# A change to a kernel

A Trainium2 kernel in Tile. Each change is traced through the code before it is run; then its result is given, and at the end why.

## The inputs

From the reference program:

~~~python
D_MODEL = 1024
BATCH = 1
SEQ = 1024
DEPTH = 1
DEC_BATCH = 1
DEC_SEQ = 64
PAST_LEN = 512
CHUNK = 64
N_META = 16
HEAD_DIM = 64
D_ATT = D_MODEL // 2
D_CONV = D_MODEL - D_ATT
N_HEADS = D_ATT // HEAD_DIM
N_KV = 2
GROUP = N_HEADS // N_KV
KV_DIM = N_KV * HEAD_DIM
WINDOW = 128
BAND_CHUNKS = -(-WINDOW // CHUNK) + 1
CONV_W = 31
RMS_EPS = 1e-6
LN_EPS = 1e-5
ATTN_SCALE = HEAD_DIM ** -0.5
SPLIT_IDX = [D_ATT, D_ATT + KV_DIM, D_ATT + 2 * KV_DIM, 2 * D_ATT + 2 * KV_DIM,
             2 * D_ATT + 2 * KV_DIM + 2 * D_CONV]
D_IN = 2 * D_ATT + 2 * KV_DIM + 3 * D_CONV
kernel_name = "hymba_swa_sink_conformer_conv_stream_step"
_drawn_inputs = setup_inputs
def setup_inputs(seed: int = 0) -> dict:
    key = jax.random.key(seed)
    ks = jax.random.split(key, 18)
    rows = min(WINDOW, PAST_LEN)
    f32 = jnp.float32
    nrm = lambda k, shp: jax.random.normal(k, shp, f32)
    return {
        "x_prompt": nrm(ks[0], (BATCH, SEQ, D_MODEL)),
        "x_sample": nrm(ks[1], (DEC_BATCH, DEC_SEQ, D_MODEL)),
        "cache_k": nrm(ks[2], (DEPTH, DEC_BATCH, rows, N_KV, HEAD_DIM)),
        "cache_v": nrm(ks[3], (DEPTH, DEC_BATCH, rows, N_KV, HEAD_DIM)),
        "state_conv": 0.5 * nrm(ks[4], (DEPTH, DEC_BATCH, CONV_W - 1, D_CONV)),
        "meta_tokens": nrm(ks[5], (N_META, D_MODEL)),
        "g_pre": 1.0 + 0.05 * nrm(ks[6], (DEPTH, D_MODEL)),
        "w_in": nrm(ks[7], (DEPTH, D_MODEL, D_IN)) * D_MODEL ** -0.5,
        "sinks": 0.5 * nrm(ks[8], (DEPTH, N_HEADS)),
        "g_att": 1.0 + 0.05 * nrm(ks[9], (DEPTH, D_ATT)),
        "conv_w": nrm(ks[10], (DEPTH, CONV_W, D_CONV)) * CONV_W ** -0.5,
        "ln_g": 1.0 + 0.05 * nrm(ks[11], (DEPTH, D_CONV)),
        "ln_b": 0.02 * nrm(ks[12], (DEPTH, D_CONV)),
        "w_pw": nrm(ks[13], (DEPTH, D_CONV, D_CONV)) * D_CONV ** -0.5,
        "g_conv": 1.0 + 0.05 * nrm(ks[14], (DEPTH, D_CONV)),
        "w_out": nrm(ks[15], (DEPTH, D_ATT + D_CONV, D_MODEL)) * (D_ATT + D_CONV) ** -0.5,
        "g_post": 1.0 + 0.05 * nrm(ks[16], (DEPTH, D_MODEL)),
    }
def setup_inputs(seed=0):
    import zlib
    import numpy as np
    out = dict(_drawn_inputs(seed))
    spreads = {}
    factors = {'sinks': 8.0, 'ln_b': 5.586}
    for name, (base, spread) in spreads.items():
        noise = np.random.default_rng([zlib.crc32(name.encode()), seed]).standard_normal(out[name].shape)
        drawn = base * np.exp(spread * noise) if base else spread * noise
        out[name] = __import__('jax').numpy.asarray(drawn.astype(out[name].dtype))
    for name, factor in factors.items():
        out[name] = (out[name] * factor).astype(out[name].dtype)
    return out
~~~

## The kernel

This version passes the check below.

~~~python
from contextlib import ExitStack, contextmanager
import numpy as np
import concourse.bass as bass
import concourse.tile as tile
from concourse import mybir
from concourse.masks import make_identity
from concourse._compat import with_exitstack
F32 = mybir.dt.float32
F32R = mybir.dt.float32r
AF = mybir.ActivationFunctionType
ALU = mybir.AluOpType
P = 128
D = 1024
SEQ = 1024
DEC = 64
META = 16
NTOK = SEQ + DEC + META
NQ = SEQ + DEC
KT = D // P
HD = 64
NH = 8
W = 31
LEFT = W - 1
UW = LEFT + SEQ + LEFT + DEC
HW = UW - LEFT
SOFF = SEQ + LEFT
CH = ((0, 384), (384, 768), (768, NTOK))
LNC = ((0, 280), (280, 560), (560, 840), (840, HW))
LNR = ((0, 256), (256, 512), (512, 768), (768, HW))
NCHUNK = SEQ // HD
NKEY = 192 + META + 1
RMS_EPS = 1e-6
LN_EPS = 1e-5
QT, AT, BT, GAT, GBT = 0, 4, 8, 12, 16
KM, VM = 20, 21
@with_exitstack
def layer_kernel(ctx: ExitStack, tc: tile.TileContext, x, w_in, w_pw, w_out, vec, g_post,
                 bias_in, cache_kT, cache_k, cache_v, stateT,
                 y_p, y_s, nk_p, nv_p, nc_p, nk_s, nv_s, nc_s):
    nc = tc.nc
    @contextmanager
    def prio(p):
        old = tc.cur_priority
        tc.cur_priority = p
        yield
        tc.cur_priority = old
    keep = tc.keep_in_program_order
    def mm(*a, **k):
        return tc.keep_in_program_order(nc.tensor.matmul(*a, **k))
    def tp(*a, **k):
        return tc.keep_in_program_order(nc.tensor.transpose(*a, **k))
    const = ctx.enter_context(tc.tile_pool(name="const", bufs=1))
    bigp = ctx.enter_context(tc.tile_pool(name="bigp", bufs=1))
    wp = ctx.enter_context(tc.tile_pool(name="wp", bufs=2))
    m4 = ctx.enter_context(tc.tile_pool(name="m4", bufs=2))
    sm = ctx.enter_context(tc.tile_pool(name="sm", bufs=2))
    psum = ctx.enter_context(tc.tile_pool(name="psum", bufs=1, space=bass.MemoryType.PSUM))
    def ps_tile(tag, bufs, name):
        return psum.tile([P, 512], F32, tag=tag, bufs=bufs, name=name)
    def chunks(ap):
        return ap.rearrange("p (c q) -> p c q", q=HD)
    def mm_ps(name):
        return ps_tile("mm", 3, name)
    def slot(tag, name, shape=(P, 1152), dt=F32):
        return m4.tile(list(shape), dt, tag=tag, bufs=4 if tag == "B" else 2, name=name)
    URG = -100000
    ident = const.tile([P, P], F32, name="ident")
    make_identity(nc, ident)
    ones_m = const.tile([P, P], F32, name="ones_m")
    nc.vector.memset(ones_m, 1.0 / 512.0)
    mhalf = const.tile([P, 1], F32, name="mhalf")
    nc.vector.memset(mhalf, -0.5)
    warm = const.tile([P, 1], F32, name="warm")
    nc.scalar.activation(warm, mhalf, AF.Sigmoid)
    vt = const.tile([P, 28 + 4 * W], F32, name="vec_t")
    bias = const.tile([P, 4, NKEY], F32, name="bias")
    kw = [const.tile([P, NKEY], F32, name=f"kw{i}") for i in range(3)]
    vB = [const.tile([P, P], F32, name=f"vB{i}") for i in range(2)]
    vcache = const.tile([P, P], F32, name="vcache")
    kTb = sm.tile([P, NTOK], F32, tag="kT", bufs=1, name="kTb")
    vTb = sm.tile([P, NTOK], F32, tag="vT", bufs=1, name="vTb")
    qb = const.tile([P, NCHUNK + 1, 4, HD], F32, name="qb")
    H = const.tile([P, 4, HW], F32, name="H")
    sqc = const.tile([P, HW], F32, name="sqc")
    ra = const.tile([P, 9], F32, name="ra")
    rc = const.tile([P, 9], F32, name="rc")
    g_pre = vt[:, 0:8]
    g_ac = vt[:, 8:16]
    ln_g = vt[:, 16:20]
    ln_b = vt[:, 20:24]
    snk = vt[:, 24:28]
    def conv_w(i, j):
        return vt[:, 28 + i * W + j:29 + i * W + j]
    def load_w(src, name, dst=None, pin=False):
        raw = wp.tile([P, KT, P], F32, tag="wraw", bufs=2, name=f"wraw{name}")
        nc.sync.dma_start(raw, src.rearrange("p (k c) -> p k c", k=KT))
        hi, lo = dst or (wp.tile([P, KT, P], F32R, tag="whi", name=f"whi{name}"),
                         wp.tile([P, KT, P], F32R, tag="wlo", name=f"wlo{name}"))
        if pin is None:
            nc.vector.tensor_copy(hi, raw)
        else:
            (keep if pin else lambda i: i)(nc.scalar.activation(hi, raw, AF.Copy))
        nc.gpsimd.tensor_tensor(out=lo, in0=raw, in1=hi.bitcast(F32), op=ALU.subtract)
        return hi, lo
    def load_in(mi, pin=False):
        return load_w(w_in[mi], f"{mi}", pin=pin)
    def xrows(T):
        return P if T < 8 else NTOK - 8 * P
    xT = []
    xis = {}
    def load_x(T):
        r = xrows(T)
        xi = slot(("T", "P", "B")[T % 3], f"x{T}", (P, D))
        keep(nc.sync.dma_start(xi[:r], x[T * P:T * P + r]))
        xis[T] = xi
    def rstd_of(dst, ss, r, n):
        nc.vector.tensor_scalar(out=ss[:r, 0:1], in0=ss[:r, 0:1], scalar1=1.0 / n, scalar2=RMS_EPS,
                                op0=ALU.mult, op1=ALU.add)
        nc.gpsimd.tensor_tensor(out=dst[:r], in0=ss[:r, 0:1], in1=mhalf[:r], op=ALU.pow)
    def rstd_y(ss, r):
        nc.vector.tensor_tensor(out=ss[:r, 0:1], in0=ss[:r, 0:1], in1=ss[:r, 1:2], op=ALU.add)
        rstd_of(ss[:, 2:3], ss, r, D)
    def prep_stats(T):
        n = T // 3
        c0, c1 = CH[n]
        if T == 3 * n:
            xT.append(bigp.tile([P, KT, 2, c1 - c0], F32R, tag=f"big{n}", name=f"xT{n}"))
        r = xrows(T)
        ss = xss[T] = sm.tile([P, 2], F32, tag="ss", bufs=3, name=f"ss{T}")
        keep(nc.scalar.activation(vTb[:r, :D], xis[T][:r], AF.Square, accum_out=ss[:r, 0:1]))
    xss = {}
    def prep_scale(T):
        r = xrows(T)
        xi, ss = xis[T], xss[T]
        rstd_of(ss[:, 1:2], ss, r, D)
        keep(nc.vector.tensor_scalar(out=xi[:r], in0=xi[:r], scalar1=ss[:r, 1:2], scalar2=None,
                                     op0=ALU.mult))
    xbank = {}
    def xtr(n, k, Ts):
        if (n, k) not in xbank:
            xbank[n, k] = ps_tile("s" if k % 2 else "pt", 2, f"xps{n}_{k}")
        ps = xbank[n, k]
        for T in Ts:
            r = xrows(T)
            i = T - 3 * n
            tp(ps[:, i * P:i * P + r], xis[T][:r, k * P:(k + 1) * P], ident[:r, :r])
    def xev(n, k):
        w = CH[n][1] - CH[n][0]
        xt = xT[n]
        ps = xbank[n, k]
        keep(nc.scalar.activation(xt[:, k, 0, :], ps[:, :w], AF.Copy, scale=g_pre[:, k:k + 1]))
        keep(nc.vector.scalar_tensor_tensor(out=xt[:, k, 1, :], in0=ps[:, :w],
                                            scalar=g_pre[:, k:k + 1], in1=xt[:, k, 0, :].bitcast(F32),
                                            op0=ALU.mult, op1=ALU.subtract))
    KS = [(k, s) for k in range(KT) for s in range(3)]
    SK = [(k, s) for k in range(KT) for s in range(2)] + [(k, 2) for k in range(KT)]
    def unit(mi, n, w, done, seq=KS):
        c0, c1 = CH[n]
        if mi not in (KM, VM) and not (AT <= mi < GAT):
            c1 = min(c1, NQ)
        wd = c1 - c0
        box = []
        def step(k, s):
            def go():
                hi, lo = w()
                if not box:
                    box.append(mm_ps(f"g{mi}_{n}"))
                lw, part = ((hi, 0), (hi, 1), (lo, 0))[s]
                mm(box[0][:, :wd], lhsT=lw[:, k, :], rhs=xT[n][:, k, part, :wd],
                   start=((k, s) == seq[0]), stop=((k, s) == seq[-1]))
                if (k, s) == seq[-1]:
                    with prio(URG):
                        done(box[0], n, c0, c1)
            return go
        return [step(k, s) for k, s in seq]
    def lazy(mi):
        box = []
        def get():
            if not box:
                box.append(pre.pop(mi, None) or load_in(mi))
            return box[0]
        return get
    queue = []
    taps = []
    pace = [9, 0]
    def fill(k):
        for _ in range(min(k, len(queue))):
            queue.pop(0)()
            pace[1] += 1
            if pace[1] >= pace[0] and taps:
                pace[1] -= pace[0]
                f, j = taps.pop(0)
                f(j)
    def drain():
        fill(len(queue))
    def ucols(c0, c1):
        out = []
        for a, b, off in ((0, SEQ, LEFT), (SEQ, NQ, 2 * LEFT), (NQ, NTOK, LEFT - NTOK)):
            s, e = max(c0, a), min(c1, b)
            if s < e:
                out.append((s, e, s + off))
        return out
    us = {}
    def ab_units(i, seq=KS):
        wa, wb = lazy(AT + i), lazy(BT + i)
        out = []
        pas = {}
        def start():
            us[i] = u = slot("B", f"u{i}")
            nc.vector.memset(u[:, 0:LEFT - META], 0.0)
            nc.sync.dma_start(u[:, LEFT + SEQ:LEFT + SEQ + LEFT], stateT[:, i, :])
        def done_a(ps, n, c0, c1):
            if n == 0:
                start()
            pas[n] = ps
        def done_b(pb, n, c0, c1):
            u = us[i]
            sg = sm.tile([P, 384], F32, tag="gate", bufs=7, name=f"sg{i}_{n}")
            nc.scalar.activation(sg[:, :c1 - c0], pb[:, :c1 - c0], AF.Sigmoid)
            for s, e, o in ucols(c0, c1):
                nc.vector.tensor_tensor(out=u[:, o:o + e - s], in0=pas[n][:, s - c0:e - c0],
                                        in1=sg[:, s - c0:e - c0], op=ALU.mult)
            if n == 2:
                conv(i)
        for n in range(3):
            out.append((unit(AT + i, n, wa, done_a, seq), unit(BT + i, n, wb, done_b, seq)))
        return out
    def conv_outs(i):
        u = us[i]
        ps = ps_tile("pt", 2, f"uo{i}")
        tp(ps[:LEFT, 0:P], u[:, SEQ:SEQ + LEFT], ident)
        tp(ps[:LEFT, P:2 * P], u[:, UW - LEFT:UW], ident)
        so = sm.tile([P, 2 * P], F32, tag="gate", bufs=7, name=f"uso{i}")
        nc.scalar.activation(so[:LEFT], ps[:LEFT, :2 * P], AF.Copy)
        nc.sync.dma_start(nc_p[:, i * P:(i + 1) * P], so[:LEFT, 0:P])
        nc.sync.dma_start(nc_s[:, i * P:(i + 1) * P], so[:LEFT, P:2 * P])
    def conv(i):
        u = us[i]
        h = H[:, i, :]
        def tap(j):
            if j == 0:
                keep(nc.vector.tensor_scalar(out=h, in0=u[:, 0:HW], scalar1=conv_w(i, 0), scalar2=None,
                                             op0=ALU.mult))
            else:
                keep(nc.vector.scalar_tensor_tensor(out=h, in0=u[:, j:j + HW], scalar=conv_w(i, j), in1=h,
                                                    op0=ALU.mult, op1=ALU.add))
        taps.extend([(tap, j) for j in range(W)])
    def gtile(name):
        return sm.tile([P, 384], F32, tag="gate", bufs=7, name=name)
    hsum = {}
    vsum = {}
    rln = {}
    def ln_pre(n):
        a, b = LNR[n]
        hc = H[:, :, a:b]
        t = hsum[n] = gtile(f"hs{n}")[:, :b - a]
        nc.gpsimd.tensor_tensor(out=t, in0=hc[:, 0], in1=hc[:, 1], op=ALU.add)
        nc.gpsimd.tensor_tensor(out=t, in0=t, in1=hc[:, 2], op=ALU.add)
        nc.gpsimd.tensor_tensor(out=t, in0=t, in1=hc[:, 3], op=ALU.add)
    def ln_mean(n):
        a, b = LNR[n]
        w = b - a
        hc = H[:, :, a:b]
        mu = mm_ps(f"mu{n}")
        mm(mu[:, :w], lhsT=ones_m, rhs=hsum[n], start=True, stop=True)
        nc.vector.tensor_tensor(out=hc, in0=hc, in1=mu[:, :w].unsqueeze(1).broadcast_to([P, 4, w]),
                                op=ALU.subtract)
        v = vsum[n] = gtile(f"vs{n}")[:, :w]
        nc.scalar.activation(v, hc[:, 0], AF.Square)
        for i in range(1, 4):
            q = gtile(f"vq{n}_{i}")[:, :w]
            nc.scalar.activation(q, hc[:, i], AF.Square)
            nc.gpsimd.tensor_tensor(out=v, in0=v, in1=q, op=ALU.add)
    def ln_tiles(n):
        a, b = LNR[n]
        return [(j, o, min(P, b - a - o)) for j, o in enumerate(range(0, b - a, P))]
    def ln_var(n):
        ps = mm_ps(f"var{n}")
        r = rln[n] = sm.tile([P, 4], F32, tag="rln", bufs=2, name=f"rln{n}")
        nc.vector.memset(r, 1.0)
        for j, o, w in ln_tiles(n):
            mm(ps[:w, 2 * j:2 * j + 2], lhsT=vsum[n][:, o:o + w], rhs=ones_m[:, 0:2], start=True, stop=True)
        for j, o, w in ln_tiles(n):
            nc.vector.tensor_scalar(out=r[:w, j:j + 1], in0=ps[:w, 2 * j:2 * j + 1], scalar1=LN_EPS,
                                    scalar2=None, op0=ALU.add)
        nt = len(ln_tiles(n))
        nc.gpsimd.tensor_tensor(out=r[:, :nt], in0=r[:, :nt], in1=mhalf.broadcast_to([P, nt]), op=ALU.pow)
    def ln_scale(n):
        a, b = LNR[n]
        w = b - a
        hc = H[:, :, a:b]
        d = gtile(f"rd{n}")[:, :w]
        for j, o, wt in ln_tiles(n):
            nc.vector.tensor_scalar(out=d[:, o:o + wt], in0=ident[:, :wt], scalar1=rln[n][:, j:j + 1],
                                    scalar2=512.0, op0=ALU.mult, op1=ALU.mult)
        ps = mm_ps(f"rstd{n}")
        mm(ps[:, :w], lhsT=ones_m, rhs=d, start=True, stop=True)
        nc.vector.tensor_tensor(out=hc, in0=hc, in1=ps[:, :w].unsqueeze(1).broadcast_to([P, 4, w]),
                                op=ALU.mult)
    def ln_silu(n):
        a, b = LNC[n]
        w = b - a
        hc = H[:, :, a:b]
        for i in range(4):
            keep(nc.scalar.activation(H[:, i, a:b], H[:, i, a:b], AF.Silu, scale=ln_g[:, i:i + 1],
                                      bias=ln_b[:, i:i + 1]))
        zh = slot("T", f"zh{n}", (P, 4, 280), F32R)
        zl = slot("P", f"zl{n}", (P, 4, 280), F32R)
        keep(nc.scalar.activation(zh[:, :, :w], hc, AF.Copy))
        nc.vector.tensor_tensor(out=zl[:, :, :w], in0=hc, in1=zh[:, :, :w].bitcast(F32),
                                op=ALU.subtract)
        for i in range(4):
            keep(nc.scalar.activation(gbs[i][:, a:b], gbs[i][:, a:b], AF.Silu))
        return zh, zl
    def pointwise(n, wpw):
        a, b = LNC[n]
        w = b - a
        zh, zl = zs[n]
        for m in range(4):
            hi, lo = wpw[m // 2]
            off = 4 * (m % 2)
            ps = mm_ps(f"pw{n}_{m}")
            for k in range(4):
                for s, (lw, z) in enumerate(((hi, zh), (hi, zl), (lo, zh))):
                    mm(ps[:, :w], lhsT=lw[:, off + k, :], rhs=z[:, k, :w],
                                     start=(k == 0 and s == 0), stop=(k == 3 and s == 2))
            with prio(URG):
                nc.vector.tensor_tensor(out=H[:, m, a:b], in0=ps[:, :w], in1=gbs[m][:, a:b], op=ALU.mult)
                if m == 0:
                    nc.scalar.activation(sqc[:, a:b], ps[:, :w], AF.Square)
                else:
                    t = sm.tile([P, 384], F32, tag="gate", bufs=7, name=f"csq{n}_{m}")
                    nc.scalar.activation(t[:, :w], ps[:, :w], AF.Square)
                    nc.gpsimd.tensor_tensor(out=sqc[:, a:b], in0=sqc[:, a:b], in1=t[:, :w], op=ALU.add)
    def row_rstd(src, r, dst, name):
        ps = ps_tile("av", 1, name)
        mm(ps[:r, 0:2], lhsT=src, rhs=ones_m[:, 0:2], start=True, stop=True)
        t = sm.tile([P, 1], F32, tag="rr", bufs=2, name=name + "t")
        nc.vector.tensor_scalar(out=t[:r], in0=ps[:r, 0:1], scalar1=RMS_EPS, scalar2=None,
                                op0=ALU.add)
        nc.gpsimd.tensor_tensor(out=dst[:r], in0=t[:r], in1=mhalf[:r], op=ALU.pow)
    asq = {}
    kb = HD + META
    att = {}
    def att_scores(c):
        sample = c == NCHUNK
        lo = 0 if sample else max(0, P - HD * c)
        ka = P - lo
        t0 = c * HD
        if sample:
            kt = kw[2]
            nc.gpsimd.tensor_copy(kt[:, P:192], kTb[:, SEQ:NQ])
        else:
            kt = kw[c % 2]
            nc.gpsimd.tensor_copy(kt[:, lo:192], kTb[:, t0 - P + lo:t0 + HD])
        sps = [ps_tile("s", 2, f"s{c}_{g}") for g in range(2)]
        for j in range(2):
            for g in range(2):
                mm(sps[g][:, j * 256 + lo:j * 256 + NKEY],
                   lhsT=qb[g * HD:(g + 1) * HD, c, 2 * j:2 * j + 2, :],
                   rhs=kt[g * HD:(g + 1) * HD, lo:NKEY], start=True, stop=True)
        T = slot("T", f"T{c}", (P, 4, NKEY))
        st = sm.tile([P, 12], F32, tag="st", bufs=2, name=f"st{c}")
        for j in range(2):
            for g in range(2):
                i = 2 * g + j
                keep(nc.vector.tensor_tensor_reduce(
                    out=T[:, i, lo:], in0=sps[g][:, j * 256 + lo:j * 256 + NKEY],
                    in1=bias[:, i, lo:], scale=-0.125, scalar=3.0e38, op0=ALU.add, op1=ALU.min,
                    accum_out=st[:, i:i + 1]))
                nc.scalar.activation(T[:, i, lo:], T[:, i, lo:], AF.Exp, scale=-1.0,
                                     bias=st[:, i:i + 1], accum_out=st[:, 4 + i:5 + i])
        att[c] = (sample, lo, ka, t0, T)
        def norm():
            keep(nc.vector.reciprocal(st[:, 8:12], st[:, 4:8]))
            for i in range(4):
                keep(nc.vector.tensor_scalar(out=T[:, i, lo:], in0=T[:, i, lo:],
                                             scalar1=st[:, 8 + i:9 + i], scalar2=None, op0=ALU.mult))
        return norm
    def att_transpose(c):
        sample, lo, ka, t0, T = att[c]
        pt = slot("P", f"PT{c}", (P, 2, 512))
        if ka:
            pa = ps_tile("pt", 2, f"pa{c}")
            for i in range(4):
                tp(pa[:ka, i * P:(i + 1) * P], T[:, i, lo:P], ident)
            nc.scalar.activation(pt[:ka, 0, :], pa[:ka, :], AF.Copy)
        pb = ps_tile("pt", 2, f"pb{c}")
        for i in range(4):
            tp(pb[:kb, i * P:(i + 1) * P], T[:, i, P:P + kb], ident)
        keep(nc.vector.tensor_copy(pt[:kb, 1, :], pb[:kb, :]))
        vps = ps_tile("av", 1, f"vps{c}")
        vb = vB[c % 2]
        va = None
        if sample:
            va = vcache
        elif ka:
            tp(vps[:ka, P:2 * P], vTb[:, t0 - P + lo:t0], ident)
            va = sm.tile([P, P], F32, tag="va", bufs=2, name=f"va{c}")
        tp(vps[:HD, 0:P], vTb[:, t0:t0 + HD], ident)
        nc.scalar.activation(vb[:HD], vps[:HD, 0:P], AF.Copy)
        if ka and not sample:
            nc.scalar.activation(va[:ka], vps[:ka, P:2 * P], AF.Copy)
        att[c] += (pt, va, vb)
    def att_values(c):
        sample, lo, ka, t0, T, pt, va, vb = att[c]
        av = ps_tile("av", 1, f"av{c}")
        for part in range(2):
            for g in range(2):
                if part == 0 and ka:
                    mm(av[g * HD:(g + 1) * HD, :256], lhsT=va[:ka, g * HD:(g + 1) * HD],
                       rhs=pt[:ka, 0, g * 256:(g + 1) * 256], start=True, stop=False)
                if part == 1:
                    mm(av[g * HD:(g + 1) * HD, :256], lhsT=vb[:kb, g * HD:(g + 1) * HD],
                       rhs=pt[:kb, 1, g * 256:(g + 1) * 256], start=(ka == 0), stop=True)
        av4 = av[:, :256].rearrange("p (t q) -> p t q", t=4)
        nc.scalar.activation(qb[:, c], av4, AF.Copy)
        Tt = c // 2
        if Tt not in asq:
            asq[Tt] = sm.tile([P, 4, P], F32, tag="asq", bufs=2, name=f"asq{Tt}")
        o = (c % 2) * HD
        nc.scalar.activation(asq[Tt][:, :, o:o + HD], av4, AF.Square)
        if c % 2 or sample:
            w = HD if sample else P
            s = asq[Tt]
            nc.gpsimd.tensor_tensor(out=s[:, 0:2, :w], in0=s[:, 0:2, :w], in1=s[:, 2:4, :w], op=ALU.add)
            nc.gpsimd.tensor_tensor(out=s[:, 0, :w], in0=s[:, 0, :w], in1=s[:, 1, :w], op=ALU.add)
    def att_stats(Tt):
        w = HD if Tt == 8 else P
        row_rstd(asq[Tt][:, 0, :w], w, ra[:, Tt:Tt + 1], f"ra{Tt}")
    warm_ps = ps_tile("av", 1, "warm_ps")
    for _ in range(14):
        mm(warm_ps[:, :P], lhsT=ident, rhs=ident, start=True, stop=True)
    keep(nc.sync.dma_start(vt, vec))
    for T in range(3):
        load_x(T)
    for T in range(3):
        prep_stats(T)
        prep_scale(T)
    pre = {AT: load_in(AT, True)}
    ab = ab_units(0, SK)
    for T in range(2):
        for k in range(4):
            xtr(0, k, [T])
        for _ in range((4, 2)[T]):
            mm(warm_ps[:, :P], lhsT=ident, rhs=ident, start=True, stop=True)
    for n in range(3):
        ua, ub = ab[n]
        Ts = list(range(3 * n, 3 * n + 3))
        for k in range(KT + 2):
            if k < KT and not (n and k < 2):
                xtr(n, k, Ts[2:] if n == 0 and k < 4 else Ts)
                xev(n, k)
            if n == 0 and k == 0:
                pre[BT] = load_in(BT, None)
                for T in range(3, 6):
                    load_x(T)
            if n < 2 and k in (2, 5, 8):
                prep_stats(3 * n + 3 + k // 3)
            if n < 2 and k in (5, 8):
                prep_scale(3 * n + 2 + k // 3)
            if k > 1:
                for u in (ua, ub):
                    for f in u[2 * k - 4:2 * k - 2]:
                        f()
        if n == 0:
            for T in range(6, 9):
                load_x(T)
        rest = ua[2 * KT:] + ub[2 * KT:]
        for i, f in enumerate(rest):
            f()
            if n < 2 and i == 1:
                prep_scale(3 * n + 5)
            if n < 2 and i in (9, 13):
                k = i // 4 - 2
                xtr(n + 1, k, [T + 3 for T in Ts])
                xev(n + 1, k)
    keep(nc.sync.dma_start(bias, bias_in))
    for t in range(4):
        nc.vector.tensor_scalar(out=bias[:, t, NKEY - 1:NKEY], in0=snk[:, t:t + 1], scalar1=8.0,
                                scalar2=None, op0=ALU.mult)
    keep(nc.sync.dma_start(kw[2][:, 0:P], cache_kT))
    keep(nc.sync.dma_start(vcache, cache_v))
    keep(nc.sync.dma_start(nk_s[0:64], cache_k[64:128]))
    keep(nc.sync.dma_start(nv_s[0:64], cache_v[64:128]))
    def add_ab(i):
        for ua, ub in ab_units(i):
            queue.extend(ua + ub)
    def add_kv(mi, dst):
        w = lazy(mi)
        for n in range(3):
            queue.extend(unit(mi, n, w, lambda ps, n, c0, c1: nc.scalar.activation(
                dst[:, c0:c1], ps[:, :c1 - c0], AF.Copy)))
    def add_q(t):
        w = lazy(QT + t)
        for n in range(3):
            queue.extend(unit(QT + t, n, w, lambda ps, n, c0, c1: nc.scalar.activation(
                qb[:, c0 // HD:c1 // HD, t, :], chunks(ps[:, :c1 - c0]), AF.Copy)))
    gbs = {}
    def add_gb(t):
        w = lazy(GBT + t)
        def done(ps, n, c0, c1):
            if n == 0:
                gbs[t] = slot("B", f"gb{t}")
                nc.gpsimd.memset(gbs[t][:, SEQ:SOFF], 0.0)
            for s, e, o in ((c0, min(c1, SEQ), c0), (max(c0, SEQ), c1, SOFF)):
                if s < e:
                    nc.scalar.activation(gbs[t][:, o:o + e - s], ps[:, s - c0:e - c0], AF.Copy)
        for n in range(3):
            queue.extend(unit(GBT + t, n, w, done))
    gas = []
    def gate_att(ready):
        for g in [g for g in gas if all(c in ready for c in range(g[2] // HD, g[3] // HD))]:
            gas.remove(g)
            t, n, c0, c1, gt = g
            keep(nc.scalar.activation(gt[:, :c1 - c0], gt[:, :c1 - c0], AF.Silu))
            dst = qb[:, c0 // HD:c1 // HD, t, :]
            nc.gpsimd.tensor_tensor(out=dst, in0=dst, in1=chunks(gt[:, :c1 - c0]), op=ALU.mult)
    def add_ga(t):
        w = lazy(GAT + t)
        def done(ps, n, c0, c1):
            gt = sm.tile([P, 384], F32, tag="gate", bufs=7, name=f"ga{t}_{n}")
            nc.scalar.activation(gt[:, :c1 - c0], ps[:, :c1 - c0], AF.Copy)
            gas.append((t, n, c0, c1, gt))
        for n in range(3):
            queue.extend(unit(GAT + t, n, w, done))
    add_ab(1)
    fill(60)
    conv_outs(0)
    drain()
    add_kv(KM, kTb)
    fill(60)
    conv_outs(1)
    drain()
    add_ab(2)
    drain()
    add_kv(VM, vTb)
    fill(60)
    conv_outs(2)
    drain()
    add_ab(3)
    fill(24)
    for i in range(3):
        nc.gpsimd.tensor_copy(kw[i][:, 192:208], kTb[:, NQ:NTOK])
        nc.gpsimd.memset(kw[i][:, 208:209], 0.0)
    mps = ps_tile("pt", 2, "mps")
    tp(mps[:META, :P], vTb[:, NQ:NTOK], ident)
    for i in range(2):
        nc.scalar.activation(vB[i][64:64 + META], mps[:META, :P], AF.Copy)
    ops_ = ps_tile("pt", 2, "ops")
    tp(ops_[:, 0:P], kTb[:, SEQ - P:SEQ], ident)
    tp(ops_[:, P:2 * P], vTb[:, SEQ - P:SEQ], ident)
    tp(ops_[:HD, 2 * P:3 * P], kTb[:, SEQ:NQ], ident)
    tp(ops_[:HD, 3 * P:4 * P], vTb[:, SEQ:NQ], ident)
    so = slot("P", "kvo", (P, 512))
    nc.scalar.activation(so[:, 0:256], ops_[:, 0:256], AF.Copy)
    nc.scalar.activation(so[:HD, 256:512], ops_[:HD, 256:512], AF.Copy)
    nc.sync.dma_start(nk_p, so[:, 0:P])
    nc.sync.dma_start(nv_p, so[:, P:2 * P])
    nc.sync.dma_start(nk_s[64:128], so[:HD, 2 * P:3 * P])
    nc.sync.dma_start(nv_s[64:128], so[:HD, 3 * P:4 * P])
    drain()
    for t in range(4):
        add_q(t)
    fill(60)
    conv_outs(3)
    drain()
    for t in range(4):
        add_gb(t)
    for t in range(4):
        add_ga(t)
    order = [NCHUNK] + list(range(NCHUNK))
    pace[0] = 8
    fill(8)
    for i in range(len(order) + 1):
        left = len(order) + 1 - i
        quota = max(24, -(-(len(queue) - 60) // left)) if i else 56
        if i < len(order):
            norm = att_scores(order[i])
        fill(32 if i == 1 else 4)
        if 7 <= i <= 10:
            ln_pre(i - 7)
        if 10 <= i <= 13:
            ln_var(i - 10)
        if 12 <= i <= 15:
            ln_scale(i - 12)
        if i >= 3:
            c = order[i - 3]
            if c % 2 or c == NCHUNK:
                att_stats(c // 2)
        if i:
            att_transpose(order[i - 1])
        fill(4)
        if i < len(order):
            norm()
        fill(12)
        if i:
            att_values(order[i - 1])
        if 8 <= i <= 11:
            ln_mean(i - 8)
        fill(quota - 20)
        if i in (13, 15):
            gate_att(order[:i])
    zs = {0: ln_silu(0)}
    wpw = [load_w(w_pw[0], "pw0"),
           load_w(w_pw[1], "pw1", [sm.tile([P, KT, P], F32R, tag=t, bufs=1, name=f"w1{t}")
                                   for t in ("kT", "vT")])]
    gate_att(order)
    drain()
    gate_att(order)
    for n in range(4):
        if n < 3:
            zs[n + 1] = ln_silu(n + 1)
        pointwise(n, wpw)
    att_stats(7)
    wo = {}
    order = [4, 5, 6, 7, 0, 1, 2, 3]
    for pz in range(3):
        ks = order[3 * pz:3 * pz + 3]
        bt = bigp.tile([P, len(ks), 2, D], F32R, tag=f"big{pz}", name=f"wo{pz}")
        for i, k in enumerate(ks):
            raw = wp.tile([P, KT * P], F32, tag="wraw", bufs=2, name=f"woraw{k}")
            nc.sync.dma_start(raw, w_out[k])
            hi = bt[:, i, 0, :]
            lo = bt[:, i, 1, :]
            nc.scalar.activation(hi, raw, AF.Copy, scale=g_ac[:, k:k + 1])
            nc.vector.scalar_tensor_tensor(out=lo, in0=raw, scalar=g_ac[:, k:k + 1],
                                           in1=hi.bitcast(F32), op0=ALU.mult, op1=ALU.subtract)
            wo[k] = (hi, lo)
    gp = slot("B", "gpost", (P, D))
    nc.sync.dma_start(gp, g_post.broadcast_to([P, D]))
    for T in range(9):
        r = P if T < 8 else HD
        t0 = T * P
        h0 = T * P if T < 8 else SOFF
        mh = wp.tile([P, KT, P], F32R, tag="whi", name=f"mh{T}")
        ml = wp.tile([P, KT, P], F32R, tag="wlo", name=f"ml{T}")
        for half in range(2):
            d = mh[:, 4 * half:4 * half + 4, :r]
            dl = ml[:, 4 * half:4 * half + 4, :r]
            if half:
                src = H[:, :, h0:h0 + r]
            else:
                src = qb[:, 2 * T:2 * T + r // HD].rearrange("p c t q -> p t c q")
                d = d.rearrange("p t (c q) -> p t c q", q=HD)
                dl = dl.rearrange("p t (c q) -> p t c q", q=HD)
            nc.scalar.activation(d, src, AF.Copy)
            nc.vector.tensor_tensor(out=dl, in0=src, in1=d.bitcast(F32), op=ALU.subtract)
        xi = slot("T", f"xr{T}", (P, D))
        nc.sync.dma_start(xi[:r], x[t0:t0 + r])
        y = slot("B", f"y{T}", (P, D))
        junk = sm.tile([P, 512], F32, tag="asq", bufs=2, name=f"yj{T}")
        ss = sm.tile([P, 3], F32, tag="yss", bufs=3, name=f"yss{T}")
        for j in range(2):
            for half in (1, 0):
                ps = mm_ps(f"y{T}_{j}_{half}")
                for k in range(4 * half, 4 * half + 4):
                    hi, lo = wo[k]
                    for s, (lw, rh) in enumerate(((mh, hi), (ml, hi), (mh, lo))):
                        mm(ps[:r, :], lhsT=lw[:, k, :r], rhs=rh[:, j * 512:(j + 1) * 512],
                                         start=(k == 4 * half and s == 0), stop=(k == 4 * half + 3 and s == 2))
                if T == 0 and j == 0 and half == 1 or j == 1 and half == 0 and T < 8:
                    Tn = T + j
                    rn = P if Tn < 8 else HD
                    hn = Tn * P if Tn < 8 else SOFF
                    row_rstd(sqc[:, hn:hn + rn], rn, rc[:, Tn:Tn + 1], f"rc{Tn}")
                ys = y[:r, j * 512:(j + 1) * 512]
                with prio(URG):
                    if half == 1:
                        nc.scalar.activation(ys, ps[:r, :], AF.Copy, scale=rc[:r, T:T + 1])
                    else:
                        nc.vector.scalar_tensor_tensor(out=ys, in0=ps[:r, :], scalar=ra[:r, T:T + 1],
                                                       in1=ys, op0=ALU.mult, op1=ALU.add)
            nc.scalar.activation(junk[:r], ys, AF.Square, accum_out=ss[:r, j:j + 1])
            nc.vector.tensor_tensor(out=ys, in0=ys, in1=gp[:r, j * 512:(j + 1) * 512], op=ALU.mult)
        rstd_y(ss, r)
        o = slot("P", f"o{T}", (P, D))
        for j in range(2):
            js = slice(j * 512, (j + 1) * 512)
            nc.vector.scalar_tensor_tensor(out=o[:r, js], in0=y[:r, js], scalar=ss[:r, 2:3], in1=xi[:r, js],
                                           op0=ALU.mult, op1=ALU.add)
            dst = y_p[t0:t0 + r] if T < 8 else y_s
            nc.sync.dma_start(dst[:, js], o[:r, js])
_OUTS = [(1024, 1024), (64, 1024), (128, 128), (128, 128), (30, 512),
         (128, 128), (128, 128), (30, 512)]
_SHAPES = [(1, 1024, 1024), (1, 64, 1024), (1, 1, 128, 2, 64), (1, 1, 128, 2, 64),
           (1, 1, 30, 512), (1, 1, 128, 2, 64), (1, 1, 128, 2, 64), (1, 1, 30, 512)]
def _head_cols(base):
    return [np.r_[base + 64 * t:base + 64 * t + 64, base + 64 * (t + 4):base + 64 * (t + 4) + 64]
            for t in range(4)]
def _plain_cols(base, n):
    return [np.arange(base + 128 * i, base + 128 * (i + 1)) for i in range(n)]
def _layout(inputs):
    f = {k: np.asarray(v) for k, v in inputs.items()}
    x = np.concatenate([f["x_prompt"][0], f["x_sample"][0], f["meta_tokens"]], axis=0)
    w = f["w_in"][0].reshape(8, 128, -1)
    cols = (_head_cols(0) + _plain_cols(1280, 4) + _plain_cols(1792, 4) + _head_cols(768)
            + _plain_cols(2304, 4) + _plain_cols(512, 2))
    w_in = np.stack([w[:, :, c].transpose(1, 0, 2).reshape(128, 1024) for c in cols])
    hrow = np.concatenate(_head_cols(0))
    orow = np.concatenate([hrow, np.arange(512, 1024)])
    w_out = f["w_out"][0][orow].reshape(8, 128, 1024)
    pw = f["w_pw"][0].reshape(4, 128, 2, 2, 128)
    w_pw = pw.transpose(2, 1, 3, 0, 4).reshape(2, 128, 1024)
    fm = lambda a: a.reshape(-1, 128).T
    sinks = f["sinks"][0].reshape(4, 2)
    vec = np.concatenate([
        fm(f["g_pre"][0]), fm(f["g_att"][0][hrow]), fm(f["g_conv"][0]), fm(f["ln_g"][0]),
        fm(f["ln_b"][0]), np.repeat(sinks.T, 64, axis=0),
        f["conv_w"][0].reshape(31, 4, 128).transpose(2, 1, 0).reshape(128, 124)], axis=1)
    bias = np.zeros((2, 64, 4, NKEY), np.float32)
    dist = np.abs(np.arange(64)[:, None] + 128 - np.arange(192)[None, :]).astype(np.float32)
    for i in range(4):
        for h2 in range(2):
            bias[h2, :, i, :192] = -8.0 * 2.0 ** -(2 * i + h2 + 1) * dist
    st = f["state_conv"][0, 0].reshape(30, 4, 128).transpose(2, 1, 0)
    ck = f["cache_k"][0, 0].reshape(128, 128)
    cv = f["cache_v"][0, 0].reshape(128, 128)
    return [x, w_in, w_pw, w_out, vec, f["g_post"].reshape(1, 1024),
            bias.reshape(128, 4, NKEY), ck.T, ck, cv, st]
_IN_NAMES = ["x", "w_in", "w_pw", "w_out", "vec", "g_post", "bias", "cache_kT", "cache_k",
             "cache_v", "stateT"]
def kernel(**inputs):
    import concourse.bacc as _bacc
    from concourse.bass_utils import run_bass_kernel_spmd as _run
    nc = _bacc.Bacc("TRN2", target_bir_lowering=False, num_devices=1)
    arrays, args = {}, []
    for name, a in zip(_IN_NAMES, _layout(inputs)):
        a = np.ascontiguousarray(a)
        arrays[f"in_{name}_dram"] = a
        args.append(nc.dram_tensor(f"in_{name}_dram", a.shape, mybir.dt.from_np(a.dtype),
                                   kind="ExternalInput").ap())
    for i, shape in enumerate(_OUTS):
        args.append(nc.dram_tensor(f"out_{i}_dram", shape, F32, kind="ExternalOutput").ap())
    with tile.TileContext(nc) as tc:
        layer_kernel(tc, *args)
    r = _run(nc, [arrays], core_ids=[0])
    return tuple(np.asarray(r.results[0][f"out_{i}_dram"]).reshape(s) for i, s in enumerate(_SHAPES))
~~~

## The check

Each version is built for the chip and then run in the instruction-level simulator with its race detector on. The run must end, and the outputs must be finite and agree with the reference within bounds. A version can fail by a data race, a semaphore race, a deadlock, NaN or inf, wrong values, a read of memory that it has not written, or a refusal by the build. The simulator fills memory that was never written with NaN and refuses most reads of bytes that still belong to an earlier tile. Tile gives a tile its slot at its first write; tiles of one tag take their slots in the order in which the code first writes them, while other ready work may be reordered; a deadlock over slots is found when the kernel is built. The race detector takes semaphore waits and drains, with what follows from them, as order. Queue order serves between TensorE's matmuls and transposes, except in the row-tile case below; on another engine it does not order a compute instruction's write after an earlier compute instruction's read, whatever the distance. It also counts as data races, when nothing orders them, two engines on one PSUM bank and 32-partition quadrant, reads included; two matmuls from different row tiles of one tiling mode into one bank and quadrant; and two Pool instructions in which different Q7 cores both read or both write the same 16 partitions, the cores being counted from each operand's start partition. A wait on an engine's compute instruction covers its earlier compute instructions. Most reads of SBUF or PSUM bytes last written under another tensor's name are refused, padding included.

## Change 1, to the kernel above

~~~diff
--- before.py
+++ after.py
@@ -117,9 +117,6 @@
         nc.vector.tensor_scalar(out=ss[:r, 0:1], in0=ss[:r, 0:1], scalar1=1.0 / n, scalar2=RMS_EPS,
                                 op0=ALU.mult, op1=ALU.add)
         nc.gpsimd.tensor_tensor(out=dst[:r], in0=ss[:r, 0:1], in1=mhalf[:r], op=ALU.pow)
-    def rstd_y(ss, r):
-        nc.vector.tensor_tensor(out=ss[:r, 0:1], in0=ss[:r, 0:1], in1=ss[:r, 1:2], op=ALU.add)
-        rstd_of(ss[:, 2:3], ss, r, D)
     def prep_stats(T):
         n = T // 3
         c0, c1 = CH[n]
@@ -182,7 +179,7 @@
         return get
     queue = []
     taps = []
-    pace = [9, 0]
+    pace = [9.5, 0]
     def fill(k):
         for _ in range(min(k, len(queue))):
             queue.pop(0)()
@@ -320,10 +317,10 @@
             hi, lo = wpw[m // 2]
             off = 4 * (m % 2)
             ps = mm_ps(f"pw{n}_{m}")
-            for k in range(4):
-                for s, (lw, z) in enumerate(((hi, zh), (hi, zl), (lo, zh))):
+            for s, (lw, z) in enumerate(((hi, zh), (lo, zh), (hi, zl))):
+                for k in range(4):
                     mm(ps[:, :w], lhsT=lw[:, off + k, :], rhs=z[:, k, :w],
-                                     start=(k == 0 and s == 0), stop=(k == 3 and s == 2))
+                       start=(k == 0 and s == 0), stop=(k == 3 and s == 2))
             with prio(URG):
                 nc.vector.tensor_tensor(out=H[:, m, a:b], in0=ps[:, :w], in1=gbs[m][:, a:b], op=ALU.mult)
                 if m == 0:
@@ -334,7 +331,9 @@
                     nc.gpsimd.tensor_tensor(out=sqc[:, a:b], in0=sqc[:, a:b], in1=t[:, :w], op=ALU.add)
     def row_rstd(src, r, dst, name):
         ps = ps_tile("av", 1, name)
-        mm(ps[:r, 0:2], lhsT=src, rhs=ones_m[:, 0:2], start=True, stop=True)
+        for o in range(0, P, r):
+            mm(ps[o:o + r, 0:2], lhsT=src, rhs=ones_m[:, 0:2], start=True, stop=True)
+        r = P
         t = sm.tile([P, 1], F32, tag="rr", bufs=2, name=name + "t")
         nc.vector.tensor_scalar(out=t[:r], in0=ps[:r, 0:1], scalar1=RMS_EPS, scalar2=None,
                                 op0=ALU.add)
@@ -419,7 +418,7 @@
         if Tt not in asq:
             asq[Tt] = sm.tile([P, 4, P], F32, tag="asq", bufs=2, name=f"asq{Tt}")
         o = (c % 2) * HD
-        nc.scalar.activation(asq[Tt][:, :, o:o + HD], av4, AF.Square)
+        nc.scalar.activation(asq[Tt][:, :, o:o + HD], qb[:, c], AF.Square)
         if c % 2 or sample:
             w = HD if sample else P
             s = asq[Tt]
@@ -570,11 +569,13 @@
     for t in range(4):
         add_ga(t)
     order = [NCHUNK] + list(range(NCHUNK))
-    pace[0] = 8
+    pace[0] = 12
     fill(8)
     for i in range(len(order) + 1):
         left = len(order) + 1 - i
         quota = max(24, -(-(len(queue) - 60) // left)) if i else 56
+        if i == 2:
+            pace[0] = 7.5
         if i < len(order):
             norm = att_scores(order[i])
         fill(32 if i == 1 else 4)
@@ -627,11 +628,13 @@
             nc.vector.scalar_tensor_tensor(out=lo, in0=raw, scalar=g_ac[:, k:k + 1],
                                            in1=hi.bitcast(F32), op0=ALU.mult, op1=ALU.subtract)
             wo[k] = (hi, lo)
+    pair = const.tile([P, P], F32, name="pair")
+    for o in range(0, P, HD):
+        nc.gpsimd.tensor_tensor(out=pair[:, o:o + HD], in0=ident[:, 0:HD], in1=ident[:, HD:P], op=ALU.add)
     gp = slot("B", "gpost", (P, D))
     nc.sync.dma_start(gp, g_post.broadcast_to([P, D]))
-    for T in range(9):
+    def merged(T):
         r = P if T < 8 else HD
-        t0 = T * P
         h0 = T * P if T < 8 else SOFF
         mh = wp.tile([P, KT, P], F32R, tag="whi", name=f"mh{T}")
         ml = wp.tile([P, KT, P], F32R, tag="wlo", name=f"ml{T}")
@@ -646,41 +649,77 @@
                 dl = dl.rearrange("p t (c q) -> p t c q", q=HD)
             nc.scalar.activation(d, src, AF.Copy)
             nc.vector.tensor_tensor(out=dl, in0=src, in1=d.bitcast(F32), op=ALU.subtract)
+        return mh, ml
+    def parts(mh, ml, half):
+        return [(k, lw, rh, k == 4 * half and s == 0, k == 4 * half + 3 and s == 2)
+                for k in range(4 * half, 4 * half + 4)
+                for s, (lw, rh) in enumerate(((mh, wo[k][0]), (ml, wo[k][0]), (mh, wo[k][1])))]
+    def rc_rstd(T):
+        r = P if T < 8 else HD
+        h0 = T * P if T < 8 else SOFF
+        row_rstd(sqc[:, h0:h0 + r], r, rc[:, T:T + 1], f"rc{T}")
+    for T in range(8):
+        t0 = T * P
+        mh, ml = merged(T)
         xi = slot("T", f"xr{T}", (P, D))
-        nc.sync.dma_start(xi[:r], x[t0:t0 + r])
+        nc.sync.dma_start(xi, x[t0:t0 + P])
         y = slot("B", f"y{T}", (P, D))
         junk = sm.tile([P, 512], F32, tag="asq", bufs=2, name=f"yj{T}")
         ss = sm.tile([P, 3], F32, tag="yss", bufs=3, name=f"yss{T}")
         for j in range(2):
+            js = slice(j * 512, (j + 1) * 512)
             for half in (1, 0):
                 ps = mm_ps(f"y{T}_{j}_{half}")
-                for k in range(4 * half, 4 * half + 4):
-                    hi, lo = wo[k]
-                    for s, (lw, rh) in enumerate(((mh, hi), (ml, hi), (mh, lo))):
-                        mm(ps[:r, :], lhsT=lw[:, k, :r], rhs=rh[:, j * 512:(j + 1) * 512],
-                                         start=(k == 4 * half and s == 0), stop=(k == 4 * half + 3 and s == 2))
-                if T == 0 and j == 0 and half == 1 or j == 1 and half == 0 and T < 8:
-                    Tn = T + j
-                    rn = P if Tn < 8 else HD
-                    hn = Tn * P if Tn < 8 else SOFF
-                    row_rstd(sqc[:, hn:hn + rn], rn, rc[:, Tn:Tn + 1], f"rc{Tn}")
-                ys = y[:r, j * 512:(j + 1) * 512]
+                for k, lw, rh, st, sp in parts(mh, ml, half):
+                    mm(ps, lhsT=lw[:, k, :], rhs=rh[:, js], start=st, stop=sp)
+                if T == 0 and j == 0 and half == 1 or j == 1 and half == 0:
+                    rc_rstd(T + j)
                 with prio(URG):
                     if half == 1:
-                        nc.scalar.activation(ys, ps[:r, :], AF.Copy, scale=rc[:r, T:T + 1])
+                        nc.scalar.activation(y[:, js], ps, AF.Copy, scale=rc[:, T:T + 1])
                     else:
-                        nc.vector.scalar_tensor_tensor(out=ys, in0=ps[:r, :], scalar=ra[:r, T:T + 1],
-                                                       in1=ys, op0=ALU.mult, op1=ALU.add)
-            nc.scalar.activation(junk[:r], ys, AF.Square, accum_out=ss[:r, j:j + 1])
-            nc.vector.tensor_tensor(out=ys, in0=ys, in1=gp[:r, j * 512:(j + 1) * 512], op=ALU.mult)
-        rstd_y(ss, r)
+                        nc.vector.scalar_tensor_tensor(out=y[:, js], in0=ps, scalar=ra[:, T:T + 1],
+                                                       in1=y[:, js], op0=ALU.mult, op1=ALU.add)
+            nc.scalar.activation(junk, y[:, js], AF.Square, accum_out=ss[:, j:j + 1])
+            nc.vector.tensor_tensor(out=y[:, js], in0=y[:, js], in1=gp[:, js], op=ALU.mult)
+        nc.vector.tensor_tensor(out=ss[:, 0:1], in0=ss[:, 0:1], in1=ss[:, 1:2], op=ALU.add)
+        rstd_of(ss[:, 2:3], ss, P, D)
         o = slot("P", f"o{T}", (P, D))
-        for j in range(2):
-            js = slice(j * 512, (j + 1) * 512)
-            nc.vector.scalar_tensor_tensor(out=o[:r, js], in0=y[:r, js], scalar=ss[:r, 2:3], in1=xi[:r, js],
-                                           op0=ALU.mult, op1=ALU.add)
-            dst = y_p[t0:t0 + r] if T < 8 else y_s
-            nc.sync.dma_start(dst[:, js], o[:r, js])
+        nc.vector.scalar_tensor_tensor(out=o, in0=y, scalar=ss[:, 2:3], in1=xi, op0=ALU.mult, op1=ALU.add)
+        nc.sync.dma_start(y_p[t0:t0 + P], o)
+    mh, ml = merged(8)
+    xi = slot("T", "xr8", (P, 512))
+    gp8 = slot("T", "gp8", (P, 512))
+    for j in range(2):
+        js = slice(j * 512, (j + 1) * 512)
+        nc.sync.dma_start(xi[j * HD:(j + 1) * HD], x[SEQ:NQ, js])
+        nc.sync.dma_start(gp8[j * HD:(j + 1) * HD], g_post[:, js].broadcast_to([HD, 512]))
+    y = slot("B", "y8", (P, 512))
+    ss = sm.tile([P, 3], F32, tag="yss", bufs=3, name="yss8")
+    for half in (1, 0):
+        ps = mm_ps(f"y8_{half}")
+        for k, lw, rh, st, sp in parts(mh, ml, half):
+            for j in range(2):
+                mm(ps[j * HD:(j + 1) * HD, :], lhsT=lw[:, k, :HD], rhs=rh[:, j * 512:(j + 1) * 512],
+                   start=st, stop=sp)
+        with prio(URG):
+            if half == 1:
+                nc.scalar.activation(y, ps, AF.Copy, scale=rc[:, 8:9])
+            else:
+                nc.vector.scalar_tensor_tensor(out=y, in0=ps, scalar=ra[:, 8:9], in1=y,
+                                               op0=ALU.mult, op1=ALU.add)
+    junk = sm.tile([P, 512], F32, tag="asq", bufs=2, name="yj8")
+    nc.scalar.activation(junk, y, AF.Square, accum_out=ss[:, 0:1])
+    sp8 = ps_tile("av", 1, "ss8")
+    mm(sp8[:, 0:1], lhsT=pair, rhs=ss[:, 0:1], start=True, stop=True)
+    nc.vector.tensor_tensor(out=y, in0=y, in1=gp8, op=ALU.mult)
+    nc.vector.tensor_scalar(out=ss[:, 1:2], in0=sp8[:, 0:1], scalar1=1.0 / D, scalar2=RMS_EPS,
+                            op0=ALU.mult, op1=ALU.add)
+    nc.gpsimd.tensor_tensor(out=ss[:, 2:3], in0=ss[:, 1:2], in1=mhalf, op=ALU.pow)
+    o = slot("P", "o8", (P, 512))
+    nc.vector.scalar_tensor_tensor(out=o, in0=y, scalar=ss[:, 2:3], in1=xi, op0=ALU.mult, op1=ALU.add)
+    for j in range(2):
+        nc.sync.dma_start(y_s[:, j * 512:(j + 1) * 512], o[j * HD:(j + 1) * HD])
 _OUTS = [(1024, 1024), (64, 1024), (128, 128), (128, 128), (30, 512),
          (128, 128), (128, 128), (30, 512)]
 _SHAPES = [(1, 1024, 1024), (1, 64, 1024), (1, 1, 128, 2, 64), (1, 1, 128, 2, 64),
~~~

### Trace

1. Hunks in order.
- a. `rstd_y` removed; its body is inlined later.
- b. `pace` 9 → 9.5: spacing of conv taps writing `H`, reading `us[i]` (tag B).
- c. `pointwise`: loops over s and k swapped, PSUM tag mm.
- d. `row_rstd`: for r = 64 two matmuls into partitions 0:64 and 64:128 of tag av, then all 128 rows processed.
- e. `Square` reads `qb[:, c]` instead of `av4`.
- f. `pace[0]` 8 → 12, then 7.5 from i = 2.
- g. New `pair` on GpSimd; `merged`, `parts`, `rc_rstd` factored; T = 0..7 loop; sample tile spread over 128 partitions × 512 columns; tags T, B, P, mm, av, yss, asq.

2. Tap supply. `conv(i)` runs inside `done_b` at n = 2 and adds 31 taps; 124 in all. Does every tap get traced before `ln_pre` reads `H`? `ln_pre(0)` at i = 7 reads `H[:, 3]`. `fill` increments `pace[1]` on every pop and subtracts only when `taps` is non-empty; at most one tap per pop.

The first block `ab_units(0)` runs outside the queue, so 31 taps wait with `pace[1]` = 0. Each unit is 24 steps. Pops before attention: ab1 144, K 72, ab2 144, V 72, ab3 144, q 288: total 864.

3. Is `taps` ever empty? With pace 9.5, tap m leaves at pop ceil(9.5m) while the list is non-empty. conv(1) is added during pop 144 (15 done). conv(2) at pop 360: 37 done of 62. conv(3) at pop 576: 60 done of 93. The list never empties. After 864 pops: 864/9.5 = 90.9, so 90 taps, `pace[1]` = 864 − 855 = 9. Remaining: 34, namely taps 91–93 of conv(2) and all 31 of conv(3). The passing version had 96 done, remainder 0, 28 left.

4. Attention phase, pops. The queue holds gb 288 plus ga 288 = 576. `fill(8)` leaves 568.
- i = 0: quota 56; fills 4+4+12+36 = 56; queue 512.
- i = 1: left 17, ceil(452/17) = 27; fills 32+4+12+7 = 55; queue 457.
- i = 2: left 16, ceil(397/16) = 25; 25 pops; 432.
- i = 3: ceil(372/15) = 25; 407. i = 4: ceil(347/14) = 25; 382. i = 5: ceil(322/13) = 25; 357. i = 6: ceil(297/12) = 25; 332.
- i = 7: `fill(4)`, then `ln_pre(0)`.

Pops at pace 12: 8+56+55 = 119. The counter total is 9+119 = 128, giving 10 taps (120), remainder 8; 24 taps left. Pops at pace 7.5 before `ln_pre(0)`: 125+4 = 129; total 137; 137/7.5 = 18.3, so 18 taps. That leaves 6.

The passing version as a check: 119+129 = 248 pops at pace 8 gives 31 ≥ 28, so all are done. The changed count falls short by 6, which calls for a recount.

5. Recount. The remainder 8 at i = 2 already exceeds 7.5, but only one tap leaves per pop: pop 1 gives 9 → 1.5; the totals hold at 137 − 135 = 2 after 18 taps. The pre-attention pops: `add_ab(1)` 3×(24+24) = 144; `add_kv` 72; `add_q` 4×72 = 288. Sum 144·3 + 72·2 + 288 = 864. `lazy` and `done` add no pops. So 90 + 10 + 18 = 118 of 124 taps are traced when `ln_pre(0)` sums `hc[:, 3]` over columns 0:256. Taps 25..30 of conv(3) are missing from `hsum[0]`.

`H[:, 3]` was written by tap 0 of conv(3) (tap 94 overall), so the read finds written, finite data. Tile orders accesses by trace order, so the partial value is read without a race.

6. Following it. i = 7 quota: left 11, ceil(272/11) = 25; 21 further pops: 2+21 = 23 → 3 taps, remainder 0.5; 3 left. i = 8: `fill(4)` gives 4.5, no tap; `ln_pre(1)` reads columns 256:512 with 3 taps missing. Then 16 pops: 20.5 → 2 taps, remainder 5.5, 1 left. `ln_mean(0)` subtracts the mean of the partial sum and squares `hc[:, 3]` with tap 30 still missing; the additive tap lands afterwards: quota ceil(247/10) = 25, 5 pops give 10.5 → last tap. `ln_pre(2)` at i = 9 is complete.

The mean error for tokens 0..255: 128 channels × 6 taps, each term weight 0.18 × u about 0.5, gives a sum with deviation about 0.09·√768 ≈ 2.5, over 512 about 0.005, against an `H` deviation near 0.5: about 1% of a sigma. The variance lacks roughly 1/31 of a quarter of channels: 0.8%, so rstd is off by about 0.4%. `y_p` rows 0..511 carry errors of order 0.5–1%. The bound is not printed; the kernel carries hi/lo float32r splits throughout, which points to near-fp32 accuracy.

7. Slot order on tag B (4 bufs). Order: x2, x5 with u0 between, x8, u1, u2, u3, gb0.. gb3. `gb0` is first written after 24 gb pops (pop 888) and needs u0, long released. gb1 at pop 960 needs u1, released at tap 62. gb2 at pop 1032 needs u2, whose last tap 93 leaves near pop 891. gb3 at gb pop 240 needs u3, read until gb/ga pop about 294. Does this deadlock? `done` for gb3 n = 0 memsets and copies on GpSimd and ScalarE before the remaining taps are traced. The passing version finished its 28 taps at pop 224, before 240. Now 119+121 = 240: total 8+121 = 129 → 17 taps, 7 left that read u3.

8. Which slot does gb3 need? Live B tiles at that point: gb0, gb1, gb2 (read in `ln_silu` and `pointwise`, far later) and u3. All four slots are held, so gb3 waits for the last tap at pop about 294. The taps are `keep`-ordered on VectorE with the `tensor_tensor_reduce`, `norm` and `pt` copy. Pop 240 falls in i = 6 (pops 220..244). The evacuation of `g19_0` waits, holding one of 3 mm banks; `g19_1` (pop 264) and `g19_2` (pop 288) hold the other two, also writing gb3. All matmuls are `keep`-ordered. The first ga unit starts at pop 289 and `mu0` comes after pop 289 (i = 8 spans 270..294, `ln_mean(0)` after 20 pops); both need an mm bank, so TensorE stalls there.

9. Does the last tap depend on TensorE past that point? It is traced at pop 292 (5.5+2 = 7.5 at the second of pops 290..294, pop 291). It follows `ln_mean(0)`, whose subtract writes `hc` including `H[:, 3, 0:256]` and whose squares read it. The last tap reads and writes all of `H[:, 3]`, so it waits on that subtract, which waits on `mu0`, which needs an mm bank, and also queues behind the ga matmul of pop 289. The banks free only when gb3 gets a slot, which needs u3 released by that last tap. The cycle closes: tap → subtract → `mu0` → mm slot → gb3 write → u3 release → tap.

10. Remaining hunks. (c) start and stop stay first and last. (d) and the sample matmuls use partitions 0:64 and 64:128, different quadrants; the Trainium skill page "PSUM — Partial Sum Buffer" states such groups are independent. (e) `qb[:, c]` is copied just before, gating comes later. `pair` maps p to p mod 64 correctly. The fp32 one-column `sp8` matmul: the Trainium skill does not say it is refused.

11. Weighing. The slot cycle of steps 8–9 holds on every schedule and surfaces at build, ahead of the value error of step 6. The forecast is a deadlock over slots; wrong values rank second.

Verdict before the run: it deadlocks (chance of passing: 3 in 100).

### Result

The version deadlocked.

~~~text
DeadlockException: Deadlock detected!
Tile rln2_2863 (needed by I-2864, InstMemset from kernel.py::277) is waiting for a slot of tag 'rln' of pool 'sm' (bufs=2); all of that tag's slots are held by rln0_2653, rln1_2752.
Tile gb3_2324 (needed by I-2325, InstMemset from kernel.py::504) is waiting for a slot of tag 'B' of pool 'm4' (bufs=4); all of that tag's slots are held by gb0_1743, gb1_1853, gb2_2074, u3_1135.
Tile g12_0_2496 (needed by I-2497, InstMatmult from kernel.py::49) is waiting for a slot of tag 'mm' of pool 'psum' (bufs=3); all of that tag's slots are held by g19_0_2247, g19_1_2327, g19_2_2415.
Tile whi14_3103 (needed by I-3105, InstActivation from kernel.py::102) is waiting for a slot of tag 'whi' of pool 'wp' (bufs=2); all of that tag's slots are held by whi12_2492, whi13_2804.
Tile wrawpw0_3373 (needed by I-3374, InstDMACopy from kernel.py::96) is waiting for a slot of tag 'wraw' of pool 'wp' (bufs=2); all of that tag's slots are held by wraw14_3101, wraw15_3333.
If the tiles on a line above must be live at the same time, raise bufs= for their tag or give some of them another tag.
  line 774, in kernel: with tile.TileContext(nc) as tc:
~~~

## Trying a fix

Steps 8 and 9 found it: `gb3` waits on tag B for `u3`, while `g19_0`, `g19_1` and `g19_2` hold all three mm banks. Pace 7.5 leaves taps of `u3` beyond pop 240. This repair is to finish all 24 remaining taps before that write and before `ln_pre(0)`.

~~~diff
--- before.py
+++ after.py
@@ -576,5 +576,5 @@
         quota = max(24, -(-(len(queue) - 60) // left)) if i else 56
         if i == 2:
-            pace[0] = 7.5
+            pace[0] = 5
         if i < len(order):
             norm = att_scores(order[i])
~~~

At i = 2 the counter holds 8 with 24 taps left. Pace 5 needs 120 counts, so 112 more pops: the last tap is traced at attention pop 231, before `gb3` at 240 and `ln_pre(0)` after 248. This also cures step 6's partial sums. The remaining risk is what the deadlock hid, above all the float32r matmuls of the sample tile into partitions 64:128 and the one-column `sp8`. Chance of passing: 82 in 100.

The patched version was refused by the build.

~~~text
DOES NOT COMPILE: (Matmult: I-4490)Source Kernel "kernel:"File "kernel.py",line 49 [INTERNAL_ERROR] [NCC_IXCG864] ISA check failed
 6# 0x000055BF20D7259B in bin/walrus_driver
[cut]
~~~

### A second try, on top of the first

The first deadlock is gone, and a fault that it hid now shows. The message puts Matmult I-4490 at line 49, the `mm` wrapper, and is cut before it names a caller. Counting tiles and instructions on from `wrawpw0_3373` and I-3374 leads to about the start of the `y8` matmuls, some fifty before `sp8`. The likely culprit is therefore the one with j = 1: `lw` and `rh` are float32r, and its output starts at partition 64. The Trainium skill page "PSUM — Partial Sum Buffer" says that float32r matmuls force col_grp 0xf, all four column groups, which cannot fit that start. `att_values` writes partitions 64:128 with plain fp32 operands and was never refused. A repair must feed both column tiles as fp32, which keeps the 128-partition layout.

~~~diff
--- before.py
+++ after.py
@@ -701,5 +701,6 @@
         for k, lw, rh, st, sp in parts(mh, ml, half):
             for j in range(2):
-                mm(ps[j * HD:(j + 1) * HD, :], lhsT=lw[:, k, :HD], rhs=rh[:, j * 512:(j + 1) * 512],
+                mm(ps[j * HD:(j + 1) * HD, :], lhsT=lw[:, k, :HD].bitcast(F32),
+                   rhs=rh[:, j * 512:(j + 1) * 512].bitcast(F32),
                    start=st, stop=sp)
         with prio(URG):
~~~

The bitcast leaves the bytes and the hi and lo split alone and only drops the float32r mode, so the output at partition 64 is of the form `att_values` already uses. All three partial products stay, and `start` and `stop` still act on separate quadrants. No space or slot changes. What remains is that the refused matmul may have been another one, and that `sp8` with one output column has not been shown to pass. Chance of passing: 80 in 100.

The patched version passed the check.

The run confirms both repairs together for the check; the patched version was not run on a chip. It cures the faults: pace 5 ends the taps before `gb3` is written, and the sample products stay spread over 128 partitions. They give up float32r mode. The reading of I-4490 as a j = 1 `y8` matmul was a guess at left-out text. The second patch changes only the `y8` matmuls, so the pass puts the refused matmul among them. Both j were patched together, so j = 1 alone is not proven the culprit. That a repair must feed both column tiles as fp32 is not shown either: the j = 0 form, float32r operands with 64 output rows from partition 0, already stood in the passing kernel at T = 8. The one-column `sp8` passed.

## Why change 1 failed

Two rules decide the case. By the check, Tile gives a slot at the first write, so a tile's last reader must not depend on work queued behind banks that the waiting write holds. Pace 9, then 8, ended the taps at pop 224 and kept this order.

By the Trainium skill page "PSUM — Partial Sum Buffer", float32r matmuls force all column groups. That the build therefore refuses such an output at partition 64 is inferred, and the last run agrees. Before the change, every float32r output started at partition 0.

On a chip. The build stops while the instructions are being ordered, so no program exists and nothing reaches a chip.

The trace in hindsight. Steps 8 and 9 decided the first fault.

Step 7, "x2, x5 with u0 between, x8", is false: `load_x` for 3..8 is traced before `done_a` calls `start()`, so the order is x2, x5, x8, u0.

Step 9, "traced at pop 292", is false: 8 + (291 − 119) = 180 = 24 × 7.5, so it is pop 291, as its own bracket states.

Step 6 rested on an unprinted bound and a guessed size of `u`; those values were never run. Step 10 passed the sample matmuls on their quadrants and did not weigh their float32r operands, where the build's refusal most likely lay. Its doubt on the one-column `sp8` matmul is settled: the patched version keeps it and passes the check.

To carry over. When the rate of deferred work or the order of a work queue changes, count the trace position of a tile's last reader against the first write of the tile that needs its slot. If the reader comes later, check whether it depends on anything queued behind the PSUM banks that the waiting write holds. When a matmul's output moves to another start partition, check its operand dtype as well as its quadrants.
